# A change to a kernel

A Trainium2 kernel in Tile. Each change is traced through the code before it is run; then its result is given, and at the end why.

## The inputs

From the reference program:

~~~python
D_MODEL = 1024
BATCH = 1
SEQ = 1024
DEPTH = 1
GRID_W = 64
CTX_LEN = 256
N_DIR = 2
S5_WIDTH = 1024
S5_GROUP = 16
S5_GROUPS = S5_WIDTH // S5_GROUP
S5_STATE = 64
S5_DT_MIN = 1e-3
S5_DT_MAX = 1e-1
RWKV_WIDTH = 1024
RWKV_HEAD = 64
RWKV_HEADS = RWKV_WIDTH // RWKV_HEAD
LORA_W = 64
LORA_A = 64
LORA_G = 128
RWKV_COLS = 3 * RWKV_WIDTH + LORA_W + LORA_A + LORA_G
RWKV_SPLITS = (RWKV_WIDTH, 2 * RWKV_WIDTH, 3 * RWKV_WIDTH, 3 * RWKV_WIDTH + LORA_W, 3 * RWKV_WIDTH + LORA_W + LORA_A)
N_IN = S5_WIDTH + RWKV_COLS + 2 * D_MODEL
D_FF = 2816
RMS_EPS = 1e-6
LNX_EPS = 64e-5
kernel_name = "hybrid_s5_rwkv7_convffn_prefix_dit"
_first_inputs = setup_inputs
_narrow_inputs = setup_inputs
~~~

The reference program's inputs, by name, type and shape:

~~~text
x: float32 [1, 1024, 1024]
c: float32 [1, 1024]
ctx: float32 [1, 256, 1024]
c_ctx: float32 [1024]
w_mod: float32 [1, 1024, 6144]
b_mod: float32 [1, 6144]
norm1_g: float32 [1, 1024]
norm2_g: float32 [1, 1024]
w_in: float32 [1, 1024, 6400]
s5_a_re: float32 [1, 2, 64, 64]
s5_a_im: float32 [1, 2, 64, 64]
s5_log_dt: float32 [1, 2, 64]
s5_b_re: float32 [1, 2, 64, 64, 16]
s5_b_im: float32 [1, 2, 64, 64, 16]
s5_c_re: float32 [1, 2, 64, 16, 64]
s5_c_im: float32 [1, 2, 64, 16, 64]
s5_d: float32 [1, 1024]
s5_glu_w: float32 [1, 1024, 2048]
rwkv_mu: float32 [1, 3328]
rwkv_w0: float32 [1, 2, 1024]
rwkv_w_up: float32 [1, 2, 64, 1024]
rwkv_a0: float32 [1, 2, 1024]
rwkv_a_up: float32 [1, 2, 64, 1024]
rwkv_g_up: float32 [1, 128, 1024]
rwkv_k_k: float32 [1, 1024]
rwkv_k_a: float32 [1, 1024]
rwkv_r_k: float32 [1, 2, 16, 64]
rwkv_lnx_g: float32 [1, 1024]
rwkv_lnx_b: float32 [1, 1024]
rwkv_w_out: float32 [1, 1024, 1024]
w_out: float32 [1, 1024, 1024]
ffn_w_up: float32 [1, 1024, 5632]
ffn_conv_w: float32 [1, 3, 5632]
ffn_conv_b: float32 [1, 5632]
ffn_w_down: float32 [1, 2816, 1024]
final_norm_g: float32 [1024]
~~~

## The kernel

This version passes the check below. Parts that the changes do not touch are left out, as marked.

~~~python
import heapq
import math
from contextlib import ExitStack
import numpy as np
import concourse.bass as bass
import concourse.tile as tile
from concourse import mybir
FT = mybir.dt.float32
FR = mybir.dt.float32r
I32 = mybir.dt.int32
AF = mybir.ActivationFunctionType
OP = mybir.AluOpType
# ... lines 13 to 16 left out
CTX = 256
LAT = 1024
T = CTX + LAT
# ... lines 20 to 30 left out
def pool(E, st, name, bufs=1, space=None, side=None):
# ... lines 32 to 36 left out
    return st.enter_context(E.tc.tile_pool(name=name, bufs=bufs, **kw))
def constants(E):
    nc, p = E.nc, E.const
    E.par_t = p.tile([128, NPAR], FT, name="par_t")
    nc.sync.dma_start(E.par_t, E.I["par"])
    E.par = lambda n, i: E.par_t[:, OFF[n] + i:OFF[n] + i + 1]
    E.ident = p.tile([128, 128], FT, name="ident")
    E.mask = p.tile([128, 128], FT, name="mask")
    with ExitStack() as st:
        jp = pool(E, st, "jp").tile([128, 128], FT, name="jp")
        nc.gpsimd.iota(jp, pattern=[[1, 128]], base=0, channel_multiplier=-1, allow_small_or_imprecise_dtypes=True)
        nc.vector.tensor_scalar(E.ident, jp, 0.0, None, op0=OP.is_equal)
        for o in OWN:
            nc.vector.tensor_scalar(E.mask[o, 0:64], jp[o, o], 0.0, None, op0=OP.is_gt)
            nc.vector.tensor_scalar(E.mask[o, 64:128], jp[o, o], 0.0, None, op0=OP.is_ge)
    E.ones = p.tile([128, 128], FT, name="ones")
    nc.vector.memset(E.ones, 1.0)
    E.bones = p.tile([128, 128], FT, name="bones")
# ... lines 55 to 57 left out
    E.center = p.tile([128, 128], FT, name="center")
    nc.vector.scalar_tensor_tensor(E.center, E.bones, -1.0 / 64, E.ident, op0=OP.mult, op1=OP.add)
    E.omu = p.tile([128, 26], FT, name="omu")
    nc.vector.tensor_scalar(E.omu, E.par_t[:, OFF["mu"]:OFF["mu"] + 26], -1.0, 1.0, op0=OP.mult, op1=OP.add)
    E.half = p.tile([128, 48], FT, name="half")
    nc.vector.tensor_scalar(E.half[:, 0:32], E.par_t[:, OFF["w0"]:OFF["w0"] + 32], 0.5, None, op0=OP.mult)
    nc.vector.tensor_scalar(E.half[:, 32:48], E.par_t[:, OFF["rk"]:OFF["rk"] + 16], 0.5, None, op0=OP.mult)
    E.ka2 = p.tile([128, 8], FT, name="ka2")
    nc.vector.tensor_scalar(E.ka2, E.par_t[:, OFF["ka"]:OFF["ka"] + 8], -1.0, 2.0, op0=OP.mult, op1=OP.add)
    E.ln_half = p.tile([128, 1], FT, name="ln_half")
# ... lines 68 to 70 left out
    E.cond = E.const.tile([128, 8, 2], FT, name="cond")
    nc.scalar.activation(E.cond[:, :, 0], E.par_t[:, OFF["c"]:OFF["c"] + 8], AF.Silu)
    nc.scalar.activation(E.cond[:, :, 1], E.par_t[:, OFF["cc"]:OFF["cc"] + 8], AF.Silu)
    E.mod = E.const.tile([128, 48, 2], FT, name="mod")
def mod_set(E, wp, ps, pm, ms, half):
# ... lines 76 to 85 left out
    for q in qs:
        nc.scalar.activation(ms[32 * q:32 * q + 2, :], pm[32 * q:32 * q + 2, :], AF.Copy)
    for q in (half, 2 + half):
# ... lines 89 to 93 left out
        m = slice(4 * q, 4 * q + 4)
        bm = E.par_t[:, OFF["bmod"] + 4 * q:OFF["bmod"] + 4 * q + 4]
        nc.vector.tensor_add(E.mod[:, m, :], pt, bm[:, :, None].to_broadcast([128, 4, 2]))
def add_squares(E, wp, pss, xs, first, last):
    nc = E.nc
    for q, x in enumerate(xs):
# ... lines 100 to 104 left out
def inv_rms(E, wp, pss, pst, out):
# ... lines 106 to 108 left out
    nc.scalar.activation(t, pss[:, :m], AF.Copy)
    nc.tensor.matmul(pst[:, :m], E.ones, t, start=True, stop=True)
    rsqrt(E, wp, pst[:, :m], out, 1.0 / (32 * 1024), 1e-6)
def rsqrt(E, wp, src, out, scale, eps):
    nc = E.nc
    m = src.shape[-1]
    v = wp.tile([128, 512], FT, tag="rs_v", name="rs_v", bufs=1)[:, :m]
    y = wp.tile([128, 512], FT, tag="rs_y", name="rs_y", bufs=1)[:, :m]
    nc.vector.tensor_scalar(v, src, scale, eps, op0=OP.mult, op1=OP.add)
# ... lines 118 to 122 left out
def rsqrt_small(E, w, src, scale, eps, lo=None):
# ... lines 124 to 126 left out
    if lo is None:
        first = lambda: nc.vector.tensor_scalar(v, src(), scale, eps, op0=OP.mult, op1=OP.add)
    else:
        first = lambda: nc.vector.tensor_scalar(v, src(), lo, None, op0=OP.max)
# ... lines 131 to 144 left out
def load_w(E, wp, src, n=1024, dst=None):
    nc = E.nc
    lo = (dst or wp).tile([128, n], FR, tag="wlo", name="wlo")
    hi = (dst or wp).tile([128, n], FR, tag="whi", name="whi")
    for c in (slice(0, n // 2), slice(n // 2, n)):
        raw = wp.tile([128, n // 2], FT, tag="wraw", name="wraw", bufs=E.nraw)
        nc.sync.dma_start(raw, src[:, c])
        nc.scalar.activation(hi[:, c], raw, AF.Copy)
        nc.vector.tensor_sub(lo[:, c], raw, hi[:, c])
    return hi, lo
def dense(E, wp, ps, src, rhs, chunks, evac, first=None):
    nc = E.nc
    hi, lo = first or load_w(E, wp, src)
    for t0, n in chunks:
        pt = ps.tile([128, 512], FT, tag=E.dtag, name="pd")
        for k in range(8):
            c = slice(128 * k, 128 * k + 128)
# ... lines 162 to 166 left out
def stage_norm(E, st, spc, kp):
    nc, ps = E.nc, E.ps
    hp = pool(E, st, "hp")
    E.hh = hp.tile([128, 8, T], FR, name="hh")
    E.hl = hp.tile([128, 8, T], FR, name="hl")
    with ExitStack() as s_x:
        xp = pool(E, s_x, "xp", side="right")
        x = xp.tile([128, 8, T], FT, name="x")
        rs = xp.tile([128, T], FT, name="rs")
        with ExitStack() as s_w:
# ... lines 177 to 179 left out
            for k in range(8):
                nc.sync.dma_start(x[:, k, 0:CTX], E.I["ctxT"][128 * k:128 * k + 128, :])
                nc.sync.dma_start(x[:, k, CTX:], E.I["xT"][128 * k:128 * k + 128, :])
# ... lines 183 to 194 left out
        for half in range(2):
            hs = slice(4 * half, 4 * half + 4)
# ... lines 197 to 199 left out
            for t0, n in CH_ALL:
                c = slice(t0, t0 + n)
                for k in range(4 * half, 4 * half + 4):
                    nc.vector.tensor_mul(x[:, k, c], x[:, k, c], rs[:, c])
            for t0, n in CH_ALL:
                c = slice(t0, t0 + n)
                for k in range(4 * half, 4 * half + 4):
                    for i, (a, b) in ((1, (0, CTX)), (0, (CTX, T))):
# ... lines 208 to 218 left out
        for k in range(8):
            nc.gpsimd.dma_start(E.xn_d[k], x[:, k, CTX:])
# ... lines 221 to 239 left out
def cmul(E, p, ar, ai, br, bi, cr, ci, shape, tag, neg_i=False):
# ... lines 241 to 252 left out
def s5_tables(E, sp, kp, st):
# ... lines 254 to 259 left out
    for d in range(2):
        src = E.I["s5dt"][d:d + 1, :]
        nc.sync.dma_start(ldt[64 * d:64 * d + 64, :], src.to_broadcast([64, G]))
# ... lines 263 to 312 left out
    E.pin = sp.tile([128, 2, 8, G], FT, name="s5_pin")
    E.pout = kp.tile([128, 2, 8, G], FT, name="s5_pout")
    f, b = slice(0, 64), slice(64, 128)
# ... lines 316 to 330 left out
    E.s5dd = kp.tile([128, 16], FT, name="s5_d")
# ... lines 332 to 334 left out
    E.id4 = kp.tile([128, 16], FT, name="s5_id")
# ... lines 336 to 341 left out
    E.bb_d = E.dram.tile(sh, FT, name="s5bb_d")
# ... lines 343 to 353 left out
def s5_pow(E, sp, pw, x, g0, neg_i=False):
    sh = [128, 4, 8, 16]
    pv = [pw[:, r, :, g0:g0 + 4].rearrange("p s g -> p g s")[:, :, :, None].to_broadcast(sh) for r in range(2)]
# ... lines 357 to 359 left out
    cmul(E, sp, pv[0], pv[1], xv[0], xv[1], tr, ti, sh, "s5tt", neg_i=neg_i)
    return tr, ti
def s5_in(E, sp, ps, q):
    nc = E.nc
    S = sp.tile([128, 2, 16, 8, 20], FT, tag="s5S", name="s5S", bufs=2)
    for i4 in range(4):
# ... lines 366 to 372 left out
        for gp in range(2):
# ... lines 374 to 377 left out
            nc.scalar.activation(bt[:, 2 * gp:2 * gp + 2], pb, AF.Copy)
        for r in range(2):
            for gs in (0, 2):
# ... lines 381 to 386 left out
                o = slice(4 * i4 + gs, 4 * i4 + gs + 2)
                nc.scalar.activation(S[:, r, o], pst.rearrange("p g (k j) -> p g j k", j=8), AF.Copy)
    return S
def s5_scan(E, sp, S, q):
    nc = E.nc
    gs = slice(16 * q, 16 * q + 16)
    def step(out, src, j, n):
        sh = [128, 2, 16, n]
        for r, pw in ((0, E.p8[:, :, j - 1, gs]), (1, E.p8i[:, :, j - 1, gs])):
            t = sp.tile([128, 2, 16, 20], FT, tag="s5A", name="s5A", bufs=1)[:, :, :, 0:n]
            nc.vector.tensor_mul(t, src[:, r:r + 1].to_broadcast(sh), pw[:, :, :, None].to_broadcast(sh))
# ... lines 398 to 404 left out
def s5_kernels(E, sp, ps):
    nc = E.nc
    E.cd = E.dram.tile([16, 128, 3, 512], FT, name="s5cd")
    bb = s5_bbar(E, sp)
    for g0 in range(0, 64, 4):
# ... lines 410 to 415 left out
        for d in range(2):
            l = slice(64 * d, 64 * d + 64)
# ... lines 418 to 427 left out
        nc.scalar.activation(KA.rearrange("p j c -> p (j c)"), pk, AF.Copy)
# ... lines 429 to 431 left out
        for g in range(4):
            dst = E.cd[g0 // 4, :, 2, 128 * g:128 * g + 128].rearrange("(s c) x -> c s x", c=16)
            src = KAf[32 * g:32 * g + 16, 0:128]
            src = bass.AP(src.tensor, src.offset, [src.ap[0], [16, 8], [1, 128]])
            nc.scalar.dma_start(dst[:, ::-1], src)
def s5_out(E, sp, ps, S, q):
    nc = E.nc
    for i4 in range(4):
        g0 = 16 * q + 4 * i4
        M = sp.tile([128, 4, 128], FT, tag="s5tt", name="s5M")
# ... lines 442 to 444 left out
        cc = sp.tile([128, 2, 4, 128], FT, tag="s5H", name="s5cc", bufs=3)
        nc.sync.dma_start(cc.rearrange("p r g x -> p r (g x)"), E.cd[g0 // 4, :, 0:2, :])
        H = sp.tile([128, 2, 4, 128], FT, tag="s5H", name="s5H", bufs=3)
        o = slice(4 * i4, 4 * i4 + 4)
        f, b = slice(0, 64), slice(64, 128)
        for r in range(2):
            Hr, Sr = H[:, r].rearrange("p g (m i) -> p g i m", i=8), S[:, r, o]
            nc.scalar.activation(Hr[f, :, 1:8], Sr[f, :, 0:7, 4:20], AF.Copy)
            nc.scalar.activation(Hr[b, :, 0:7], Sr[b, :, 6::-1, 19:3:-1], AF.Copy)
        Hm = H.rearrange("p r g (m i) -> p r g i m", i=8)
        nc.scalar.activation(Hm[f, :, :, 0], S[f, :, o, 7, 3:19], AF.Copy)
        nc.scalar.activation(Hm[b, :, :, 7], S[b, :, o, 7, 18:2:-1], AF.Copy)
        py = ps.tile([128, 4, 128], FT, tag="ch", name="s5py")
# ... lines 458 to 466 left out
        nc.scalar.activation(y, pyf, AF.Copy)
# ... lines 468 to 476 left out
def shift_lerp(E, m, raw, xs, lat_only):
    nc = E.nc
    def add(pa, pb, out, src):
        nc.vector.scalar_tensor_tensor(out, src, E.par_t[pa:pb, OFF["mu"] + m:OFF["mu"] + m + 1], out,
                                       op0=OP.mult, op1=OP.add)
    cuts = [0, 832, 1664, 2496, 3328]
    for qi in range(4):
# ... lines 484 to 486 left out
        o = xs[pa:pb, CTX:]
        s = raw[pa:pb, CTX:]
# ... lines 489 to 498 left out
    if not lat_only:
        if m < 13:
            add(0, 128, xs[:, 1:CTX], raw[:, 0:CTX - 1])
        else:
            add(0, 128, xs[:, 0:CTX - 1], raw[:, 1:CTX])
def stage_a(E):
    nc = E.nc
    with ExitStack() as st:
# ... lines 507 to 513 left out
        E.u_load = u_load
        def u_job(i):
            ut = wp.tile([128, 8, 160], FT, tag="raw", name="ut")
            def evac(pt, t0, n):
                nc.scalar.activation(ut[:, :, t0 // 8:(t0 + n) // 8], pt.rearrange("p (c s) -> p s c", s=8), AF.Copy)
# ... lines 519 to 521 left out
        def rw_job(m, chunks):
            raw = wp.tile([128, T], FT, tag="raw", name="raw")
            xs = wp.tile([128, T], FT, tag="xs", name="xs")
            def evac(pt, t0, n):
                nc.scalar.activation(raw[:, t0:t0 + n], pt, AF.Copy)
                nc.scalar.activation(xs[:, t0:t0 + n], pt, AF.Copy, scale=E.omu[:, m:m + 1])
# ... lines 528 to 530 left out
        def k_job(j):
            xs = rw_job(8 + j, CH_ALL)
            nc.gpsimd.dma_start(E.k_d[j], xs)
            kk = wp.tile([128, T], FT, tag="raw", name="kk")
# ... lines 535 to 537 left out
                nc.scalar.activation(sq, xs[:, t0:t0 + 640], AF.Square, scale=E.par("kk", j))
                head_sums(E, pk[:, t0 // 64:], sq, 5)
            w = [wp.tile([128, 20], FT, tag=f"rs{i}", name=f"rs{i}", bufs=1) for i in range(3)]
            for f in rsqrt_small(E, w, lambda: pk[:, 0:20], None, None, 1e-24):
                f()
            def finish():
                for t0, n in CH_ALL:
                    pb = ps.tile([128, 512], FT, tag="pz", name="pkr")
                    head_spread(E, pb, w[1][:, t0 // 64:], n // 128)
                    nc.vector.scalar_tensor_tensor(kk[:, t0:t0 + n], xs[:, t0:t0 + n], E.par("kk", j), pb[:, :n],
                                                   op0=OP.mult, op1=OP.mult)
                nc.gpsimd.dma_start(E.kk_d[j], kk)
            return finish
        u_job(0)
        u_job(1)
        with ExitStack() as st2:
            s5_kernels(E, pool(E, st2, "s5k", 2, side="right"), ps)
        s_k.close()
        sp = pool(E, st, "s5p", side="right")
        S = s5_in(E, sp, ps, 0)
        for q in range(4):
            if q < 3:
                u_job(2 * q + 2)
                u_job(2 * q + 3)
                nxt = s5_in(E, sp, ps, q + 1)
            s5_scan(E, sp, S, q)
            s5_out(E, sp, ps, S, q)
            S = nxt
        xs = rw_job(24, CH_ALL)
        nc.scalar.activation(xs[0:64], xs[0:64], AF.Tanh)
        nc.gpsimd.dma_start(E.wda_d, xs)
        xs = rw_job(25, CH_LAT)
        nc.scalar.activation(xs[:, CTX:], xs[:, CTX:], AF.Sigmoid)
        nc.gpsimd.dma_start(E.gd_d, xs[:, CTX:])
        for j in range(8):
            finish = k_job(j)
            xs = rw_job(16 + j, CH_ALL)
            finish()
            nc.gpsimd.dma_start(E.v_d[j], xs)
            vt = wp.tile([128, 10, 128], FT, tag="raw", name="vt")
            for i in range(0, 10, 4):
                pv = ps.tile([128, 4, 128], FT, tag="pz", name="pvt")
                m = min(4, 10 - i)
                for q in range(m):
# ... lines 582 to 590 stand in the diff
    nc, p = E.nc, E.pc
    E.m65 = p.tile([128, 4 * 65], FT, name="m65")
    nc.vector.memset(E.m65, 1.0)
    nc.vector.memset(E.m65[:, 0:4 * 65:65], 0.0)
class Group:
    pass
OWN = (slice(0, 64), slice(64, 128))
BATCHES = ((0, 8), (8, 8), (16, 4))
BATCH = lambda i: max(b for b in range(3) if BATCHES[b][0] <= i)
def batch(slot, bi):
    n = BATCHES[bi][1]
    return slot.tile[:, 0:2 * n].rearrange("p (d c) t -> p d c t", d=2)
def v3(t):
    return t.rearrange("p (c t) -> p c t", t=64)
class Node:
    __slots__ = ("eng", "cost", "deps", "succ", "emit", "due", "take", "give", "left", "ready", "bank", "cols", "fill", "tag", "key", "pri", "second")
    def __init__(self, eng, cost, deps, emit):
        self.eng, self.cost, self.emit = eng, cost, emit
        self.deps = [x for x in deps if x is not None]
        self.succ, self.due, self.take, self.give, self.ready = [], 1e9, None, None, 0.0
        self.cols, self.fill, self.tag, self.key, self.second = 0.0, None, None, False, None
LAG = {"p": 0.27, "a": 0.22, "v": 0.22, "g": 0.25, "s": 2.2, None: 0.0}
LX, LS = 0.02, 1.5
class Plan:
    def __init__(self, banks):
        self.nodes = []
        self.free = {k: list(v) for k, v in banks.items()}
    def add(self, eng, cost, deps, emit=None, take=None, give=None):
        n = Node(eng, cost, deps, emit)
        n.take, n.give = take, give
        self.nodes.append(n)
        return n
    def second(self, n):
        n.second = Node(None, 0.0, [], None)
        n.second.take = n.take
        return n.second
    def order(self):
        for e in "pavg":
            LAG[e] += LX
        LAG["s"] += LS
        nodes = self.nodes
        for n in nodes:
            n.left = 0
        for n in nodes:
            for d in set(n.deps):
                d.succ.append(n)
# ... lines 637 to 655 left out
        seq = {id(n): i for i, n in enumerate(nodes)}
# ... lines 657 to 659 left out
        for n in nodes:
            if n.give is not None:
                givers.setdefault(id(n.give), []).append(n)
# ... lines 663 to 668 left out
        def pick(h):
            skip, best = [], None
            while h and best is None:
# ... lines 672 to 674 left out
                else:
                    skip.append(x)
# ... lines 677 to 683 left out
        while True:
            best = None
            while returns and returns[0][0] <= now + 1e-9:
                _, _, kind, bank = heapq.heappop(returns)
                self.free[kind].append(bank)
# ... lines 689 to 728 left out
            if n.eng == "p":
                hot.append((now, n.cols))
# ... lines 731 to 743 left out
            out.append(n)
# ... lines 745 to 757 left out
        self.plan, self.tile, self.users = plan, tile, []
    def renew(self):
        n = self.plan.add(None, 0.0, self.users)
        self.users = []
        return n
def prep_nodes(E, g, c0, d, k):
    nc, j, pl = E.nc, g.j, E.plan
# ... lines 765 to 769 left out
    t0 = 64 * c0
    if d == 1 and lat:
        t0 = CTX + T - t0 - n
    ts = slice(t0, t0 + n)
    bs = slice(t0 - CTX, t0 - CTX + n)
    o_ = (lambda t: t) if d == 0 else (lambda t: t[:, ::-1])
    blk = g.B[c0]
    lane = E.lanes[k % LANES]
    own = lane.renew()
    gates = [own, blk.gate, g.Lgate[bi], g.PCgate, g.wlload, E.wload]
# ... lines 780 to 782 left out
    Q, A, BT, L = blk.Q[:, d], blk.A[:, d], blk.BT[:, d], batch(g.L[bi], bi)[:, d, i0:i0 + 4]
    RB = blk.RB[:, d] if lat else None
    use = []
    def op(eng, cost, deps, emit, **kw):
        x = pl.add(eng, cost, deps, emit, **kw)
        use.append(x)
        x.tag = (g.idx, c0, d)
        return x
    def dma(dst, src):
        return op("s", 0.5, [lgate], lambda: nc.sync.dma_start(dst, src))
# ... lines 793 to 798 left out
    def z():
        for o, x in zip(OWN, zs):
# ... lines 801 to 803 left out
    for half in range(2):
        b = 16 * half + 8 * d + j
        def tanh(half=half, b=b):
            src = o_(E.ps(zs[half])[:, 0:n])
            nc.scalar.activation(ta if half else P[:, :, 1:65], src if half else v3(src), AF.Tanh,
                                 bias=E.half[:, b:b + 1], scale=0.5)
        th.append(op("a", 0.36, [zn, ms], tanh, give=zs[half]))
# ... lines 811 to 828 left out
    if lat:
# ... lines 830 to 833 left out
        g.done.append(op("g", 1.0, [bon], lambda: nc.gpsimd.dma_start(E.bon_d[j, d, :, bs], r)))
    sc, sb = [], None
    for h in range(2):
        w = op("p", (0.5 if lat else 0.4), sc[-1:] or bk + [bkk] + q + rq, None, take=None if h else "F")
        sc.append(w)
        sb = sb if h else pl.second(w)
        def mm(h=h, first=sc[0]):
            pb, pk = (E.ps(x).rearrange("p (q t) -> p q t", t=128) for x in (first, sb))
            for i in (2 * h, 2 * h + 1):
                for e in range(2):
                    nc.tensor.matmul(pb[OWN[e], i, 0:nn], BK[OWN[e], i, 0:64], Q[OWN[e], i, 0:nn], start=True,
                                     stop=True, tile_position=(64 * e, 64 * e))
                for e in range(2):
                    nc.tensor.matmul(pk[OWN[1 - e], i, 0:nn], BK[OWN[e], i, 64:128], Q[OWN[e], i, 0:nn], start=True,
# ... lines 848 to 851 left out
    lev = op("a", 0.38, [sc[1]], lambda: nc.scalar.activation(L, pt(first)[:, :, 0:64], AF.Copy), give=first)
    g.Lnodes[bi].append(lev)
    lev.key = True
    g.L[bi].users.append(lev)
# ... lines 856 to 859 left out
    cp = op("a", 0.6 if lat else 0.38, [sc[1]], lambda: nc.scalar.activation(A[:, :, 0:nn], pt(sb)[:, :, 0:nn], AF.Copy),
# ... lines 861 to 863 left out
    tp = op("p", 0.35, bk + [bkk, blk.gate], None, take="F")
    tb = pl.second(tp)
    def tr():
        pb, pk = (E.ps(x)[:, 0:256].rearrange("p (i t) -> p i t", t=64) for x in (tp, tb))
        for i in range(nb):
            for e in range(2):
                nc.tensor.matmul(pb[OWN[e], i], BK[OWN[e], i, 0:64], E.ident[OWN[e], OWN[e]], start=True, stop=True,
                                 tile_position=(64 * e, 64 * e))
            for e in range(2):
                nc.tensor.matmul(pk[OWN[1 - e], i], BK[OWN[e], i, 64:128], E.ident[OWN[e], OWN[e]], start=True,
                                 stop=True, tile_position=(64 * e, 64 - 64 * e))
    tp.emit = tr
    bt = [op("a", 0.38, [tp], lambda x=x, k=k: nc.scalar.activation(
        BT[:, :, k, :], E.ps(x)[:, 0:256].rearrange("p (i t) -> p i t", t=64), AF.Copy), give=x)
        for k, x in enumerate((tp, tb))]
# ... lines 879 to 881 left out
    g.PC.users.append(pc)
    blk.users += q + rq + mq + mrb + bt
    blk.q[d], blk.a[d], blk.y[d], blk.bt[d], blk.pc[d] = q + rq, mq, mrb, bt, pc
def inverse_nodes(E, g, bi):
    nc, pl = E.nc, E.plan
    nb = BATCHES[bi][1]
    m = 2 * nb
    L, S, M = g.L[bi], E.inv, E.mrg
# ... lines 890 to 894 left out
    grp = [(h, 64 * e + 32 * h, slice((2 * e + h) * m, (2 * e + h + 1) * m)) for h in range(2) for e in range(2)]
    LD, TD, AD = E.inv_d[E.nbatch % len(E.inv_d)]
    E.nbatch += 1
    half = [(slice(64 * a, 64 * a + 4 * m), slice(16 * a, 16 * a + 16)) for a in range(2)]
    sq = lambda t, o, m0, m1, c0, c1: t[o].rearrange("l (m w) -> l m w", w=16)[:, m0:m1, c0:c1]
    gate, mgate, txg = S.renew(), M.renew(), g.TXgate[bi]
    use = []
    def op(eng, cost, deps, emit, **kw):
        x = pl.add(eng, cost, deps, emit, **kw)
        use.append(x)
# ... lines 905 to 908 left out
    last = [op("s", 0.5, st + [gate], lambda o=o, b=b: nc.sync.dma_start(
        sq(LN, o, 0, 16, 0, 16), LD[0:4 * m, b, b])) for o, b in half]
    al = slice(0, 64 + 4 * m)
# ... lines 912 to 925 left out
    at = [op("s", 0.5, sa + [mgate], lambda s=s, ln=ln: nc.sync.dma_start(AT[s:s + 32, 0:m], AD[ln].rearrange("c s t -> s c t")))
          for h, s, ln in grp]
# ... lines 928 to 931 left out
    def merge(deps, cost, width, mm, cut=8, n=m, c00=0):
        ws = []
        for c in range(0, n, cut):
            w = op("p", cost * cut, deps + ws[-1:], None, take="F" if not ws else None)
            ws.append(w)
# ... lines 937 to 942 left out
    def mm1(pz, i, c):
        for h, s, ln in grp:
            r = slice(s, s + 16)
            nc.tensor.matmul(pz[r, i, :], Lf[r, c, 32 * h + 16:32 * h + 32], AT[r, c, 0:16], start=True, stop=True,
                             tile_position=(s, s))
    def mm2(pz, i, c):
        for h, s, ln in grp:
            r = slice(s, s + 16)
            nc.tensor.matmul(pz[r, i, :], ZT[r, c, 0:16], TB[r, c, 16:32], start=True, stop=True, tile_position=(s, s))
    def mm3(pz, i, c):
        for h, s, ln in grp[0:2]:
            r = slice(s, s + 16)
            nc.tensor.matmul(pz[s:s + 32, i, :], TB[r, c, :], ZT[r, c, 0:16], start=True, stop=True,
                             tile_position=(s, s))
    cost16 = 0.06 + m / 75.0
    f, w, pz = merge(at, 0.105, 16, mm1)
    z1 = [op("a", cost16, [w], lambda s=s, pz=pz: nc.scalar.activation(ZT[s:s + 16, 0:m, 0:16], pz()[s:s + 16], AF.Copy),
             give=f) for h, s, ln in grp]
    f, w, pz = merge(z1 + tb, 0.105, 16, mm2)
    z2 = [op("a", cost16, [w] + tx, lambda h=h, s=s, pz=pz: nc.scalar.activation(
        Tf[s:s + 16, 0:m, 32 * h + 16:32 * h + 32], pz()[s:s + 16], AF.Copy), give=f) for h, s, ln in grp]
    f, w3, pz = merge(z1 + tb, 0.08, 16, mm3)
    a3 = [op("v", 0.06 + m / 60.0, [w3], lambda s=s, pz=pz: nc.vector.tensor_add(
        AT[s:s + 32, 0:m, 0:16], AT[s:s + 32, 0:m, 0:16], pz()[s:s + 32]), give=f) for s in (0, 64)]
    g.tx[bi] = [None, None]
    for d in range(2):
        def mm4(pz, i, c):
            for s in (0, 64):
                nc.tensor.matmul(pz[s + 32:s + 64, i, :], Lf[s:s + 32, c, 32:64], AT[s:s + 32, c, :],
                                 start=True, stop=True, tile_position=(s, s + 32))
        def mm5(pz, i, c):
            for s in (0, 64):
                nc.tensor.matmul(pz[s:s + 32, i, :], ZT[s + 32:s + 64, c, :], Tf[s + 32:s + 64, c, 32:64],
                                 start=True, stop=True, tile_position=(s + 32, s))
        cs = slice(d * nb, d * nb + nb)
        f, w, pz = merge(a3, 0.07, 32, mm4, 4, nb, d * nb)
        z4 = [op("a", 0.32, [w] + z2, lambda s=s, pz=pz, cs=cs: nc.scalar.activation(
            ZT[s + 32:s + 64, cs], pz()[s + 32:s + 64], AF.Copy), give=f) for s in (0, 64)]
        f, w, pz = merge(z4, 0.07, 32, mm5, 4, nb, d * nb)
        g.tx[bi][d] = [op("a", 0.32, [w], lambda s=s, pz=pz, cs=cs: nc.scalar.activation(
            Tf[s:s + 32, cs, 32:64], pz()[s:s + 32], AF.Copy), give=f) for s in (0, 64)]
    M.users += use
    L.users += st + use
    TX.users += use
def chain_nodes(E, g):
    nc, pl, j = E.nc, E.plan, g.j
    at = lambda i: (g.B[i // 4 * 4], i % 4)
    due = lambda i: (20 * g.idx + i + 1) * PERIOD / 20
    slot = lambda ring, i: ring[(20 * g.idx + i) % len(ring)]
    BX, BU = E.banks[4], E.banks[5]
    pX = BX[:, 0:128].rearrange("p (d t) -> p d t", d=2)
    pU = BU[:, 0:128].rearrange("p (d t) -> p d t", d=2)
    pS = BU[:, 128:256].rearrange("p (d t) -> p d t", d=2)
    HALF = (0, 1)
    def values(c0):
        B, t0 = g.B[c0], 64 * c0
        sl, gate = E.V.next()
        B.V, B.Vslot = sl.tile, sl
        for d in HALF:
            for e in HALF:
                src = E.vT_d[j, d, t0:t0 + 256, 64 * e:64 * e + 64].rearrange("(i t) c -> t i c", t=64)
                n = pl.add("s", 0.5, [gate], lambda d=d, e=e, src=src: nc.sync.dma_start(sl.tile[OWN[1 - e], d], src))
                B.a[d].append(n)
                sl.users.append(n)
    def own(out, d, w, x, **kw):
        for e in HALF:
            nc.tensor.matmul(out[OWN[e], d], w[OWN[e]], x[OWN[e]], skip_group_check=True, tile_position=(64 * e, 64 * e), **kw)
    def other(out, d, w, x):
        for e in HALF:
            nc.tensor.matmul(out[OWN[e], d], w[OWN[1 - e]], x[OWN[1 - e]], start=d == 0, stop=False,
                             skip_group_check=True, tile_position=(64 - 64 * e, 64 * e))
    values(0)
    state = list(E.tail)
    def step(i):
        nonlocal state
        lat, end = i >= 4, i == NCH - 1
        bi = BATCH(i)
        B, s = at(i)
        TX, si = g.TX[bi], i - BATCHES[bi][0]
        tx = batch(TX, bi)
        Q, A, BT, RB = B.Q, B.A, B.BT, B.RB
        X, U, SP, S = (slot(r, i) for r in (E.X, E.U, E.SP, E.S))
        use = []
        def op(eng, cost, deps, emit, **kw):
            x = pl.add(eng, cost, deps, emit, **kw)
            use.append(x)
            return x
        if not end and s == 3:
            values(i + 1)
        if not end:
            BN, sn = at(i + 1)
        first = B.a[0] + B.a[1] if i == 0 else []
        kt = [] if end else [B.bt[0][1], B.bt[1][1]]
        gx = op("p", 0.35, state + B.q[0] + B.q[1] + kt + first, None)
        def g1():
            for d in HALF:
                if not end:
                    other(pS, d, BT[:, d, s, 1, :], B.V[:, d, s, :])
                if i == 0:
                    other(pX, d, A[:, d, s, 0:64], B.V[:, d, s, :])
                else:
                    own(pX, d, Q[:, d, s, 0:64], S.tile[:, d], start=False, stop=True)
        gx.emit, gx.cols = g1, 512
        ex = op("a", 0.3, [gx, X.renew()], lambda: nc.scalar.activation(X.tile, pX, AF.Copy))
        sp = []
        if not end and i > 0:
            w = SP.renew()
            sp = [op("a", 0.24, state + [B.pc[d], w], lambda d=d: nc.scalar.activation(
                SP.tile[:, d], S.tile[:, d], AF.Copy, scale=g.PC.tile[:, d, i:i + 1])) for d in HALF]
        gu = op("p", 0.35, [ex] + g.tx[bi][0] + g.tx[bi][1], None, take="Y" if lat else None)
        py = lambda: E.ps(gu)[:, 0:128].rearrange("p (d t) -> p d t", d=2)
        def g2():
            for d in HALF:
                if lat:
                    other(py(), d, B.V[:, d, s, :], A[:, d, s, 64:128])
                own(pU, d, tx[:, d, si, :], X.tile[:, d], start=end and d == 0, stop=True)
        gu.emit, gu.cols = g2, 512
        X.users.append(gu)
        TX.users.append(gu)
        eu = op("v", 0.28, [gu, U.renew()], lambda: nc.vector.tensor_copy(U.tile, pU))
        B.users += [gx, gu]
        B.Vslot.users += [gx, gu]
        S.users += [gx] + sp
        if not end:
            gs = op("p", 0.35, [eu, B.bt[0][0], B.bt[1][0]] + BN.a[0] + BN.a[1], None)
            BN.users.append(gs)
            BN.Vslot.users.append(gs)
            def g3():
                for d in HALF:
# ... lines 1072 to 1074 left out
            U.users.append(gs)
# ... lines 1076 to 1083 left out
            state = [op("v", 0.25, [gs, w, B.pc[d]] + sp, lambda d=d: update(d)) for d in HALF]
# ... lines 1085 to 1090 left out
        if lat:
            y = op("p", 0.6, [eu] + B.y[0] + B.y[1], None)
            def g4():
                for d in HALF:
                    own(py(), d, U.tile[:, d], RB[:, d, s, :], start=False, stop=False)
                for d in HALF:
                    own(py(), d, S.tile[:, d], Q[:, d, s, 64:128], start=False, stop=True)
            y.emit, y.cols = g4, 512
            S.users.append(y)
            U.users.append(y)
            ey = op("a", 0.3, [y], lambda: nc.scalar.activation(
                RB[:, :, s, :], py(), AF.Copy), give=gu)
            ey.due = due(i) + 2
            B.out.append(ey)
            if s == 3:
                for d in HALF:
                    g.done.append(op("g", 1.0, B.out, lambda d=d: nc.gpsimd.dma_start(
                        E.y_d[j, d, :, 64 * (i - 7):64 * (i - 3)], RB[:, d].rearrange("p c t -> p (c t)"))))
        B.users += use
        B.Vslot.users += use
    return step
def final_nodes(E, g):
    nc, pl, j = E.nc, E.plan, g.j
    done = pl.add(None, 2.0, g.done)
    if g.idx == 7:
        for b in E.blocks[:3]:
# ... lines 1117 to 1119 left out
            E.fin.slots.append(x)
    for t0 in range(0, LAT, 256):
        sl, gate = E.fin.next()
        Y, y1, b0, b1, vb, gd = (sl.tile[:, i] for i in range(6))
        gw = E.gw[id(sl)]
        c = slice(t0, t0 + 256)
        use = []
        def op(eng, cost, deps, emit, **kw):
            n = pl.add(eng, cost, deps, emit, **kw)
            n.fill = GDUE
            use.append(n)
            return n
        def load(dst, src):
            return op("s", 0.5, [gate, done], lambda: nc.sync.dma_start(dst, src))
# ... lines 1134 to 1139 left out
        lv, lg = load(vb, E.v_d[j, :, CTX + t0:CTX + t0 + 256]), load(gd, E.gd_d[:, c])
# ... lines 1141 to 1143 left out
        a = op("a", 0.27, [pc], lambda Y=Y, pc=pc: nc.scalar.activation(Y, E.ps(pc)[:, 0:256], AF.Copy, scale=E.par("lg", j)), give=pc)
        q = op("a", 0.27, [pc], lambda y1=y1, pc=pc: nc.scalar.activation(y1, E.ps(pc)[:, 0:256], AF.Square), give=pc)
        b = op("v", 0.34, lb, lambda b0=b0, b1=b1: nc.vector.tensor_add(b0, b0, b1))
        pv = op("p", 0.43, [q], None, take="F")
        pv.emit, pv.cols = lambda pv=pv, y1=y1: head_sums(E, E.ps(pv), y1, 2), 16
        w = [b1[:, 4 * i:4 * i + 4] for i in range(3)]
        r = b
        for i, f in enumerate(rsqrt_small(E, w, lambda pv=pv: E.ps(pv)[:, 0:4], 1.0 / 64, 64e-5)):
            r = op("v", 0.07, [r] if i else [r, pv], f, **({} if i else {"give": pv}))
# ... lines 1153 to 1162 left out
        sl.users += use
def mod_nodes(E, s):
    nc, pl = E.nc, E.plan
    first = last = None
    q4 = range(4)
    for k, h in [(k, h) for k in range(8) for h in (0, 256)]:
        sl, gate = E.fin.next()
        ld = pl.add("s", 0.5, [gate], lambda sl=sl, k=k, h=h: nc.sync.dma_start(
            sl.tile[:, 0:4], E.I["wmod"][4 * s:4 * s + 4, :, k, h:h + 256].rearrange("q p c -> p q c")))
# ... lines 1172 to 1174 left out
        def mm(k=k, sl=sl, h=h):
            for q in q4:
                nc.tensor.matmul(E.ps(first)[32 * q:32 * q + 2, h:h + 256], E.cond[:, k, :], sl.tile[:, q],
                                 start=k == 0 and h == 0, stop=k == 7, tile_position=(0, 32 * q), skip_group_check=True)
        n.emit, n.cols, n.fill = mm, 64, FDUE
        sl.users = [ld, n]
        last = n
    sl, gate = E.fin.next()
    ms = sl.tile[:, 0:2].rearrange("p a b -> p (a b)")
    zero = pl.add("g", 0.5, [gate], lambda: nc.gpsimd.memset(ms, 0.0))
    cp = [pl.add("a", 0.48, [last, zero], lambda q=q: nc.scalar.activation(
        ms[32 * q:32 * q + 2], E.ps(first)[32 * q:32 * q + 2], AF.Copy), give=first) for q in q4]
# ... lines 1187 to 1197 left out
    sl.users = [zero, n] + cp
# ... lines 1199 to 1214 left out
def filler_nodes(E, p):
    nc, pl = E.nc, E.plan
# ... lines 1217 to 1223 left out
    def add(eng, cost, deps, emit, **kw):
        n = pl.add(eng, cost, deps, emit, **kw)
        n.fill = FDUE
        return n
    def split(src, hi, lo, deps, scale=1.0):
        raw, gate = raws.next()
        r = raw.tile
        ld = add("s", 0.5, [gate], lambda: nc.sync.dma_start(r, src))
        h = add("a", 0.52, [ld] + deps, lambda: nc.scalar.activation(hi, r, AF.Copy, scale=scale))
        l = add("v", 0.6, [h], lambda: nc.vector.scalar_tensor_tensor(lo, r, scale, hi, op0=OP.mult, op1=OP.subtract))
        raw.users = [h, l]
        return [h, l]
    def operand(src, t0, scale=1.0):
        return [split(src[q, :, t0:t0 + 512], xh[:, q, :], xl[:, q, :], [xs[q].renew()], scale) for q in range(8)]
    def dense(src, x, evac):
        first = None
        for half in range(2):
            w, gate = ws.next()
            hi, lo = w.tile
            parts = split(src[:, 512 * half:512 * half + 512], hi, lo, [gate])
            for q in range(4):
                k = 4 * half + q
                n = add("p", 0.65, x[k] + parts, None, take=None if first else "D")
                first = first or n
                def mm(k=k, hi=hi, lo=lo, first=first, q=q):
                    o, c = E.ps(first), slice(128 * q, 128 * q + 128)
# ... lines 1250 to 1253 left out
                w.users.append(n)
                xs[k].users.append(n)
                if prev[0]:
                    n.deps.append(prev[0])
                prev[0] = n
        evac(first, n)
    def gate(i, t0):
        def evac(first, last):
            o, g = outs.next()
            src = lambda: E.ps(first)
            if i < 8:
                dst, mem = o.tile.rearrange("p (s n) -> p n s", s=8), o.tile.rearrange("p (s n) -> p s n", s=8)
                src = lambda: E.ps(first).rearrange("p (n s) -> p n s", s=8)
                out = E.sg_d[i].rearrange("p (s n) -> p s n", s=8)[:, :, t0 // 8:t0 // 8 + 64]
            else:
                dst = mem = o.tile
                out = E.sg_d[i, :, t0:t0 + 512]
            n = add("a", 0.48, [last, g], lambda: nc.scalar.activation(dst, src(), AF.Tanh, scale=0.5), give=first)
# ... lines 1272 to 1274 left out
    def glu(i, t0):
        m, c = i // 2, slice(t0, t0 + 512)
# ... lines 1277 to 1292 left out
    for t0 in (0, 512):
        x = operand(E.xn_d, t0)
        for i in range(16):
            dense(E.I["win"][34 + i], x, gate(i, t0))
    for t0 in (0, 512):
# ... lines 1298 to 1300 left out
def stage_b(E, js=range(8)):
    nc = E.nc
    with ExitStack() as st:
        E.plan = pl = Plan({"F": FB, "Y": (6,), "D": DB})
        tile_ = lambda p, sh, n: p.tile(sh, FT, tag=n, name=n)
        E.pc = pool(E, st, "pc", side="right")
        rwkv_consts(E)
        p = pool(E, st, "pinv", side="right")
        E.inv = Slot(pl, {n: tile_(p, [128, 256], n) for n in ("LN", "TN", "TT")})
        E.inv.tile["PR"] = tile_(p, [128, 225], "PR")
        E.mrg = Slot(pl, {n: tile_(p, [128, 16, 32], n) for n in ("AT", "ZT", "TB")})
        nc.gpsimd.memset(E.inv.tile["TN"], 0.0)
        nc.gpsimd.memset(E.inv.tile["TN"][:, 0:256:17], 1.0)
        E.tail = []
        E.nbatch = 0
# ... lines 1316 to 1319 left out
        Ls = Ring(pl, [tile_(p, [128, n, 64], f"L{k}") for k, n in enumerate(wide)])
        E.X, E.U, E.SP, E.S = ([Slot(pl, tile_(p, [128, 2, 64], f"{n}{k}")) for k in range(m)]
                               for n, m in (("X", 2), ("U", 3), ("SP", 2), ("S", 3)))
        PCs = [Slot(pl, tile_(p, [128, 2, NCH], f"PC{k}")) for k in range(3)]
        wls = Ring(pl, [tile_(p, [128, 2, 128], f"wl{k}") for k in range(2)])
        E.lanes = []
        for k in range(LANES):
# ... lines 1327 to 1330 left out
            E.lanes.append(Slot(pl, t))
        E.loads = [Slot(pl, [tile_(p, [128, 256], f"{n}{k}") for n in ("kk", "kx", "r")]) for k in range(NLOAD)]
        E.V = Ring(pl, [tile_(p, [128, 2, 4, 64], f"V{k}") for k in range(3)])
        ring = []
        for k in range(NBLK):
# ... lines 1336 to 1342 left out
            ring.append(b)
        E.blocks = ring
        nl = k = 0
        E.wda = tile_(p, [128, T], "wda")
        E.wload = pl.add("s", 0.5, [], lambda: nc.sync.dma_start(E.wda, E.wda_d))
        E.ps = lambda n: E.banks[n.bank]
        p = pool(E, st, "pfill")
        E.fin = Ring(pl, [tile_(p, [128, 6, 256], f"fin{k}") for k in range(NFIN)])
        E.gw = {id(x): tile_(p, [128, 128], f"gw{k}") for k, x in enumerate(E.fin.slots)}
        for s in (1, 2):
            mod_nodes(E, s)
        def pair(idx, j):
            g = Group()
            g.idx, g.j, g.B, g.tx, g.done = idx, j, {}, [None] * 3, []
            wl, gate = wls.next()
            g.wl = wl.tile
            def load():
                for half, n in enumerate(("w_up", "a_up")):
                    nc.sync.dma_start(wl.tile[64 * half:64 * half + 64], E.I[n].rearrange("d l c -> l d c")[
                        :, :, j * 128:(j + 1) * 128])
            g.wlload = pl.add("s", 1.0, [gate], load)
# ... lines 1364 to 1368 left out
        def blk_of(g, c0):
# ... lines 1370 to 1374 left out
            b.gate = pl.add(None, 0.0, t.users)
            b.users = t.users = []
            b.q, b.a, b.y, b.bt, b.pc, b.out = *([None] * 2 for _ in range(5)), []
            g.B[c0] = b
        filler_nodes(E, p)
        for idx, j in enumerate(js):
            g = pair(idx, j)
            for bi, (i0, n) in enumerate(BATCHES):
                L, gate = Ls.next()
                g.L.append(L)
                g.Lgate.append(gate)
                g.Lnodes.append([])
# ... lines 1387 to 1391 left out
                for x, y in zip((g.TX, g.TXgate), TXs.next()):
                    x.append(y)
# ... lines 1394 to 1402 left out
        with E.tc.manual_schedule(engines={ET.PE, ET.Activation, ET.DVE}):
# ... lines 1404 to 1406 left out
def split_in(E, hi, lo, x):
    E.nc.scalar.activation(hi, x, AF.Copy)
    E.nc.vector.tensor_sub(lo, x, hi)
def stage_c(E):
# ... lines 1411 to 1416 left out
    def operand(name, side="right", st=s_r):
# ... lines 1418 to 1464 left out
    for (t0, n), q in zip(CHS, pss):
        c = slice(t0, t0 + n)
        inv_rms(E, np_, q, ps.tile([128, 512], FT, tag="d", name="pst"), rs[:, c])
# ... lines 1468 to 1475 left out
    def conv(m, out):
# ... lines 1477 to 1479 left out
        def evac(pt, t0, n):
            nc.scalar.activation(z[:, 1 + t0:1 + t0 + n], pt, AF.Copy)
# ... lines 1482 to 1494 left out
    def down(i, k, t0, n):
        sp, hp = ((pp, wp), (dp, dp))[i // 2 % 2]
        ph = sp.tile([128, 512], FR, tag="ph", name="ph")
        pl = sp.tile([128, 512], FR, tag="pl", name="pl")
        split_in(E, ph, pl, p[:, k, t0:t0 + n])
        return ph, pl, *load_w(E, wp, E.I["down"][128 * k:128 * k + 128, :], dst=hp)
    def products(o, m, k, x):
        ph, pl, hi, lo = x
        c = slice(128 * m, 128 * m + 128)
# ... lines 1504 to 1507 left out
    with ExitStack() as st2:
        pd = pool(E, st2, "psd", 1, MS.PSUM)
        for c0, (t0, n) in zip((0, 22), CHS):
            cs = slice(t0, t0 + n)
            o = [pd.tile([128, 512], FT, tag=f"o{m}", name=f"o{m}") for m in range(8)]
            for k in range(22 - LAST):
                x = down(c0 + k, k, t0, n)
                if c0 == 0 and k < 8:
                    nc.sync.dma_start(hx[:, k, :], E.hx_d[k])
                for m in range(8):
                    products(o[m], m, k, x)
            xs = [down(c0 + k, k, t0, n) for k in range(22 - LAST, 22)]
            for m in range(8):
                for k, x in zip(range(22 - LAST, 22), xs):
                    products(o[m], m, k, x)
                nc.vector.scalar_tensor_tensor(hx[:, m, cs], o[m], E.mod[:, 40 + m, 0:1], hx[:, m, cs],
                                               op0=OP.mult, op1=OP.add)
                if m % 4 == 3:
                    if m == 3:
                        pss = pd.tile([128, 512], FT, tag="o0", name="pss")
                    add_squares(E, dp, pss, [hx[:, i, cs] for i in range(m - 3, m + 1)], m == 3, m == 7)
            rs = dp.tile([128, 512], FT, tag="rs3", name="rs3", bufs=1)
            inv_rms(E, dp, pss, pd.tile([128, 512], FT, tag="o1", name="pst"), rs)
            for m in range(8):
                y = dp.tile([128, 512], FT, tag=f"sq{m % 4}", name="o", bufs=1)
                nc.vector.scalar_tensor_tensor(y, hx[:, m, cs], E.par("fin", m), rs, op0=OP.mult, op1=OP.mult)
                nc.sync.dma_start(E.O["outT"][128 * m:128 * m + 128, cs], y)
    E.ps_alloc()
    s_r.close()
    s_p.close()
    st.close()
NB_B = {"pz": 1, "sc": 2, "z": 1, "ch": 3, "Y": 1}
class PsumPool:
    def __init__(self, E, nb):
        self.st = ExitStack()
        self.p = pool(E, self.st, "ps", 1, MS.PSUM)
        self.nb = nb
    def tile(self, shape, dt, tag=None, name=None):
        return self.p.tile(shape, dt, tag=tag, name=name, bufs=self.nb[tag])
def body(tc, I, O):
    E = Env()
    E.tc, E.nc, E.I, E.O = tc, tc.nc, I, O
    nc = tc.nc
    def ps_alloc(nb=None):
        E.ps = PsumPool(E, nb or {"d": 4})
# ... lines 1553 to 1559 stand in the diff
        dt = lambda n, s: E.dram.tile(s, FT, name=n, tag=n)
        E.u_d = dt("u_d", [8, 128, 8, 160])
        E.ge_d = dt("ge_d", [8, 128, LAT])
        E.r_d = dt("r_d", [8, 128, LAT])
        E.k_d = dt("k_d", [8, 128, T])
        E.kk_d = dt("kk_d", [8, 128, T])
        E.v_d = dt("v_d", [8, 128, T])
        E.sg_d = dt("sg_d", [16, 128, LAT])
        E.yg_d = dt("yg_d", [8, 128, LAT])
        E.y_d = dt("y_d", [8, 2, 128, LAT])
        E.gd_d = dt("gd_d", [128, LAT])
        E.bon_d = dt("bon_d", [8, 2, 128, LAT])
        E.wda_d = dt("wda_d", [128, T])
        E.xn_d = dt("xn_d", [8, 128, LAT])
        E.vT_d = dt("vT_d", [8, 2, T, 128])
        E.inv_d = [[dt(f"{n}{k}", [64, 32, 32]) for n in ("LD", "TD", "AD")] for k in range(3)]
        E.acc_d = dt("acc_d", [8, 128, LAT])
        E.hx_d = dt("hx_d", [8, 128, LAT])
        constants(E)
        with ExitStack() as st1:
            ps_alloc(NB_B)
            E.dtag = "sc"
            stage_a(E)
            with ExitStack() as st0:
                zero = pool(E, st0, "zero").tile([64, 256], FT, name="zero")
                nc.gpsimd.memset(zero, 0.0)
                for x in E.inv_d:
                    for q in x[1:]:
                        nc.gpsimd.dma_start(q.rearrange("l (a s) t -> l a (s t)", a=4),
                                            zero[:, None, :].to_broadcast([64, 4, 256]))
            E.banks = [E.ps.tile([128, 512], FT, tag=n, name=f"bank{i}") for i, n in enumerate(
                ("ch", "ch", "ch", "z", "Y", "pz", "sc", "sc"))]
            keep = E.ps
            stage_b(E)
            E.ps = keep
            ps_free()
        E.dtag = "d"
        E.nraw = 2
        ps_alloc({"d": 5, "s": 2})
        stage_c(E)
        ps_free()
def layout(inputs):
    g = {k: np.asarray(v) for k, v in inputs.items()}
    cat = np.concatenate
    col = lambda a: a.reshape(-1, 128).T
    tiles = lambda w: np.ascontiguousarray(
        w.reshape(8, 128, w.shape[1] // 128, 128).transpose(2, 1, 0, 3).reshape(w.shape[1] // 128, 128, 1024))
    d = {
        "xT": np.ascontiguousarray(g["x"][0].T),
        "ctxT": np.ascontiguousarray(g["ctx"][0].T),
        "wmod": np.ascontiguousarray(g["w_mod"][0].reshape(8, 128, 12, 512).transpose(2, 1, 0, 3)),
        "win": tiles(g["w_in"][0]),
        "glu": tiles(g["s5_glu_w"][0]),
        "rwo": tiles(g["rwkv_w_out"][0]),
        "wo": tiles(g["w_out"][0]),
        "up": tiles(g["ffn_w_up"][0]),
        "down": np.ascontiguousarray(g["ffn_w_down"][0]),
        "par": np.ascontiguousarray(cat([
            col(g["norm1_g"]), col(g["norm2_g"]), col(g["final_norm_g"]), col(g["b_mod"]), col(g["rwkv_mu"]),
# ... lines 1619 to 1633 left out
def kernel(**inputs):
# ... lines 1635 to 1644 left out
    return np.ascontiguousarray(np.asarray(r.results[0]["outT"]).T).reshape(1, 1024, 1024)
~~~

## The check

Each version is built for the chip and then run in the instruction-level simulator with its race detector on. The run must end, and the outputs must be finite and agree with the reference within bounds. A version can fail by a data race, a semaphore race, a deadlock, NaN or inf, wrong values, a read of memory that it has not written, or a refusal by the build. The simulator fills memory that was never written with NaN and refuses most reads of bytes that still belong to an earlier tile. Tile gives a tile its slot at its first write; tiles of one tag take their slots in the order in which the code first writes them, while other ready work may be reordered; a deadlock over slots is found when the kernel is built. The race detector takes semaphore waits and drains, with what follows from them, as order. Queue order serves between TensorE's matmuls and transposes, except in the row-tile case below; on another engine it does not order a compute instruction's write after an earlier compute instruction's read, whatever the distance. It also counts as data races, when nothing orders them, two engines on one PSUM bank and 32-partition quadrant, reads included; two matmuls from different row tiles of one tiling mode into one bank and quadrant; and two Pool instructions in which different Q7 cores both read or both write the same 16 partitions, the cores being counted from each operand's start partition. A wait on an engine's compute instruction covers its earlier compute instructions. Most reads of SBUF or PSUM bytes last written under another tensor's name are refused, padding included.

## Change 1, to the kernel above

~~~diff
--- before.py
+++ after.py
@@ -582,9 +582,9 @@
                     nc.tensor.transpose(pv[:, q, :], xs[:, 128 * (i + q):128 * (i + q) + 128], E.ident)
                 nc.scalar.activation(vt[:, i:i + m], pv[:, 0:m], AF.Copy)
             nc.gpsimd.dma_start(E.vT_d[j, 0].rearrange("(i t) c -> t i c", t=128), vt)
-            for c in (slice(0, CTX), slice(CTX, T)):
-                src, dst = (E.vT_d[j, d, c].rearrange("t (h c) -> h t c", h=2) for d in range(2))
-                nc.sync.dma_start(dst, src[:, ::-1])
+            for a, b in ((0, CTX), (CTX, T)):
+                nc.sync.dma_start(E.vT_d[j, 1, a:b][::-1].rearrange("(i t) c -> t i c", t=128),
+                                    vt[:, a // 128:b // 128])
             xs = rw_job(j, CH_LAT)
             nc.gpsimd.dma_start(E.r_d[j], xs[:, CTX:])
 def rwkv_consts(E):
@@ -1553,7 +1553,7 @@
     def ps_free():
         E.ps.st.close()
     E.ps_alloc, E.ps_free = ps_alloc, ps_free
-    E.nraw = 1
+    E.nraw = 2
     with ExitStack() as st:
         E.const = pool(E, st, "const")
         E.dram = pool(E, st, "dram", 1, MS.DRAM)
~~~

### Trace

1. Hunk by hunk.
 - Hunk 1 (stage_a, v loop): two DRAM-to-DRAM copies from `E.vT_d[j, 0]` to `E.vT_d[j, 1]` become two SBUF-to-DRAM DMAs on sync, reading `vt` (`wp`, tag "raw", [128, 10, 128]) and writing `E.vT_d[j, 1]` rows 0..255 and 256..1279 through a reversed view.
 - Hunk 2 (body): `E.nraw` goes from 1 to 2 before stage_a, so tag "wraw" in `load_w` has two slots there. No PSUM bank or explicit semaphore is touched.

2. Does the new copy store the same values? Formerly, `rearrange("t (h c) -> h t c", h=2)` with `src[:, ::-1]` reversed dim 1, which is t, and left h alone. Row a+r of direction 1 therefore received time b-1-r. Now `[::-1]` makes view row p into DRAM row b-1-p, and `"(i t) c -> t i c"` with t=128 gives p = 128i+t. The source `vt[t, a//128+i]` holds time a+128i+t.
 - First trip, a=0, b=256: t=0, i=0 sends time 0 to row 255; t=127, i=1 sends time 255 to row 0.
 - Second trip, a=256, b=1280: i=0, t=0 sends time 256 to row 1279; middle i=4, t=0 sends time 768 to row 767; last i=7, t=127 sends time 1279 to row 256.
 The old map gave row 767 = a+511 the time 1279-511 = 768. The values agree, and all 128 columns keep their order.

3. Are the shapes and bounds right? Trip one has source `vt[:, 0:2]`, [128, 2, 128], against destination [128, 2, 128]. Trip two has `vt[:, 2:10]`, [128, 8, 128], against [128, 8, 128]. Rows span 0..1279 exactly once, so no destination element is named twice. Both sides are float32, so no cast is needed on the sync queue.

4. Is the operand legal for a DMA? The source takes partitions from dim 0 of `vt`, and its later dims stay inside the 1280-element row. The Trainium skill's DMA page warns about SBUF patterns whose later dims step partitions; that does not occur here. The destination has steps -128 (t), -16384 (i), 1 (c), with contiguous 512-byte runs. Trip two makes 1024 runs, 64 per engine over 16 engines, far under that page's limit of 65,535. The kernel already writes DRAM through a reversed dim in `nc.scalar.dma_start(dst[:, ::-1], src)`, but there the reversed dim is not outermost. The Trainium skill does not say that an outermost negative step on DRAM is refused. This leaves a small residual risk.

5. Who writes `vt` before the read? `for i in range(0, 10, 4)` has trips i=0 with m=4, i=4 with m=4, i=8 with m=2. The line `nc.scalar.activation(vt[:, i:i + m], pv[:, 0:m], AF.Copy)` fills 0:4, 4:8, 8:10, so all ten chunks are written under that name. The sync DMAs depend on these ScalarE writes, and Tile emits those waits. The gpsimd DMA reads the same tile; two reads do not conflict.

6. Can the slot be reused too soon? `xs = rw_job(j, CH_LAT)` next takes a "raw" tile. The release of `vt` depends on all accessors, now with three DMAs among them, so a rewrite of its slot waits for their completion. `finish()` has already issued kk's DMA, and no DMA waits on later code, so no slot cycle arises.

7. Can the DRAM side race? The gpsimd DMA writes direction 0 and the sync DMAs write direction 1: disjoint rows. The removed copies' wait on direction 0 goes with their read of it. The consumer in `values` reads `E.vT_d[j, d, t0:t0 + 256, ...]`, a tile of the DRAM pool, so Tile orders it after the writers of those rows.

8. Does the second "wraw" slot change order? In `load_w`, the first half writes slot 0 and the second slot 1; the next call returns to slot 0 after its ScalarE and VectorE readers. Those readers, `nc.scalar.activation(hi[:, c], raw, AF.Copy)` and `nc.vector.tensor_sub(lo[:, c], raw, hi[:, c])`, still see the matching raw. The second slot removes waits between these raw tiles.

9. Does it fit? The growth is 512 × 4 = 2048 bytes per partition in stage_a. `E.hh` and `E.hl` take 81,920 bytes, `s5S` 40,960, and `s5H` 12,288, but the buffer count of `wp`, the size of `E.p8` and other stage_a lines are left out. The total cannot be formed. The initial value 1 may reflect tight space, so a refusal remains possible without printed support.

10. Weighing: values, bounds, ordering and slot lifetime all close. The riskiest new access is the reversed write from `vt` into `E.vT_d[j, 1]`, closed by the index map of step 2 and by the activation that fills all ten chunks. The leftover risk is a build refusal over 2 KiB in stage_a, or over the outermost negative step. The forecast is a pass.

Verdict before the run: it passes the check (chance of passing: 70 in 100).

### Result

The version was refused by the build.

~~~text
ValueError: I-4874: neuron-cc cannot compile the DMA traced at kernel.py:586. Its destination access pattern on vT_d_73 is [[-128, 128], [-16384, 2], [1, 128]] ([step, count] in elements, after Bass reshaped it to match the other side), starting at element 196480. Dim 0 has a step of -128, and only a later dim may step backwards through DRAM. Issue one DMA for each step of dim 0, or copy in forward order and reorder afterwards (a matmul with a flipped identity reverses the partitions of finite values).
  line 1644, in kernel: r = run_bass_kernel_spmd(nc, [arrays], core_ids=[0])
~~~

## Trying a fix

The refused destination belongs to the first new sync DMA at j=0. Direction 1 of `E.vT_d` starts at element 1280·128 = 163840, and row 255 adds 32640, which gives 196480. `[::-1]` followed by `"(i t) c -> t i c"` puts t outermost with step -128 and i next with -16384. The message permits a backward step only in a later dim, and the source `vt` needs t in dim 0 for its partitions. Step 4 of the trace saw this form and discounted it. Trip two repeats it. One repair is to reverse time before the DMA. Reversing partitions of `vt` is no plain copy, but time is still the free axis in `xs`, so ScalarE can reverse each segment there. The same transposes then give a forward store from SBUF.

~~~diff
--- before.py
+++ after.py
@@ -575,15 +575,18 @@
             finish()
             nc.gpsimd.dma_start(E.v_d[j], xs)
-            vt = wp.tile([128, 10, 128], FT, tag="raw", name="vt")
-            for i in range(0, 10, 4):
-                pv = ps.tile([128, 4, 128], FT, tag="pz", name="pvt")
-                m = min(4, 10 - i)
-                for q in range(m):
-                    nc.tensor.transpose(pv[:, q, :], xs[:, 128 * (i + q):128 * (i + q) + 128], E.ident)
-                nc.scalar.activation(vt[:, i:i + m], pv[:, 0:m], AF.Copy)
-            nc.gpsimd.dma_start(E.vT_d[j, 0].rearrange("(i t) c -> t i c", t=128), vt)
-            for a, b in ((0, CTX), (CTX, T)):
-                nc.sync.dma_start(E.vT_d[j, 1, a:b][::-1].rearrange("(i t) c -> t i c", t=128),
-                                    vt[:, a // 128:b // 128])
+            for d, eng in enumerate((nc.gpsimd, nc.sync)):
+                xd = xs
+                if d == 1:
+                    xd = wp.tile([128, T], FT, tag="xs", name="xr")
+                    for a, b in ((0, CTX), (CTX, T)):
+                        nc.scalar.activation(xd[:, a:b], xs[:, a:b][:, ::-1], AF.Copy)
+                vt = wp.tile([128, 10, 128], FT, tag="raw", name="vt")
+                for i in range(0, 10, 4):
+                    pv = ps.tile([128, 4, 128], FT, tag="pz", name="pvt")
+                    m = min(4, 10 - i)
+                    for q in range(m):
+                        nc.tensor.transpose(pv[:, q, :], xd[:, 128 * (i + q):128 * (i + q) + 128], E.ident)
+                    nc.scalar.activation(vt[:, i:i + m], pv[:, 0:m], AF.Copy)
+                eng.dma_start(E.vT_d[j, d].rearrange("(i t) c -> t i c", t=128), vt)
             xs = rw_job(j, CH_LAT)
             nc.gpsimd.dma_start(E.r_d[j], xs[:, CTX:])
~~~

Both stores now walk DRAM forward. Row a+r of direction 1 receives time b-1-r through `xr`. The new tiles use existing tags and sizes, so SBUF does not grow. Tag "xs" already holds two live tiles, those of `k_job` and the v job, and `finish()` ends the former before `xr`; the two `vt` tiles need only one "raw" slot in turn. The added work is two copies and ten transposes per j. The remaining risk is the unseen effect of `E.nraw = 2`. Chance of passing: 88 in 100.

The patched version passed the check.

The run confirms that the forward stores build and that the outputs, with `E.nraw = 2` in place, meet the bounds; the patched version was not run on a chip. The patch cures the fault for the check and keeps both stores direct from SBUF. It gives up sharing one `vt` between directions. The forecast's "two copies and ten transposes per j" is short: three more activations empty `pv`. The buffer count of `wp` stands on a left-out line, so that its slots serve the added `xr` and `vt` tiles rests on the passing run.

## Why change 1 failed

The deciding rule comes from the message: dim 0 of a DMA's DRAM pattern may not step backwards, while a later dim may. Before the change, `"t (h c) -> h t c"` put h first, so `src[:, ::-1]` reversed dim 1 of a DRAM source. The destination ran forward.

On a chip. The build refuses this version, so no program exists and nothing reaches a chip.

The trace in hindsight. Step 4 went wrong. It wrote out "steps -128 (t), -16384 (i), 1 (c)" and noted that in `dst[:, ::-1]` "the reversed dim is not outermost". It then treated the outermost negative step as near legal and left "a small residual risk". Step 10 went wrong as well: it called the reversed write "closed by the index map of step 2", but a value map shows only which bytes land where, not that the build accepts the access pattern.

Both printed reversals through DRAM, the removed `src[:, ::-1]` and the kept `dst[:, ::-1]`, have a forward dim in front. The new line was the only printed one with the reversed dim outermost. That difference deserved a far lower chance of passing.

The value map of step 2, the 64 runs per engine of step 4 and the byte counts of step 9 hold on recount. The space suspicion of step 9 is not a fault: the patched version keeps `E.nraw = 2` and builds.

To carry over. When a DMA walks DRAM through a reversed view, write out the [step, count] list of its DRAM side, as reshaped to match the other side, and check that dim 0 does not step backwards. A reversal accepted in a later dim does not vouch for one in dim 0.
